# A change to a kernel

A Trainium2 kernel in Tile. Each change is traced through the code before it is run; then its result is given, and at the end why.

## The inputs

From the reference program:

~~~python
D_MODEL = 2048
BATCH = 1
SEQ = 256
DEPTH = 2
HEAD_DIM = 128
N_RET_HEADS = 6
N_ATT_HEADS = 6
N_GMLP_GROUPS = 4
RET_WIDTH = N_RET_HEADS * HEAD_DIM
ATT_WIDTH = N_ATT_HEADS * HEAD_DIM
GMLP_WIDTH = N_GMLP_GROUPS * HEAD_DIM
MIX_WIDTH = RET_WIDTH + ATT_WIDTH + GMLP_WIDTH
IN_SPLITS = (RET_WIDTH, RET_WIDTH, RET_WIDTH, RET_WIDTH,
             ATT_WIDTH, ATT_WIDTH, ATT_WIDTH,
             GMLP_WIDTH, GMLP_WIDTH)
IN_WIDTH = sum(IN_SPLITS)
RET_CHUNK = 128
ATT_BLOCK = 128
GMLP_CHUNK = 128
DILATED_PATTERNS = ((128, 1), (512, 4), (2048, 16))
D_FF = 5632
CONV_WIDTH = 3
ROPE_BASE = 10000.0
EPS = 1e-6
NEG_INF = -1e30
kernel_name = "hybrid_retention_dilated_gmlp_trunk"
_first_inputs = setup_inputs
_narrow_inputs = setup_inputs
~~~

The reference program's inputs, by name, type and shape:

~~~text
x: float32 [1, 256, 2048]
norm1_w: float32 [2, 2048]
w_in: float32 [2, 2048, 6400]
ret_norm_w: float32 [2, 768]
att_norm_w: float32 [2, 768]
gmlp_ln_w: float32 [2, 512]
gmlp_ws: float32 [2, 4, 128, 128]
gmlp_bs: float32 [2, 4, 128]
gmlp_out_w: float32 [2, 512]
w_out: float32 [2, 2048, 2048]
norm2_w: float32 [2, 2048]
w_up: float32 [2, 2048, 11264]
conv_w: float32 [2, 3, 11264]
conv_b: float32 [2, 11264]
w_down: float32 [2, 5632, 2048]
final_norm_w: float32 [2048]
~~~

## The kernel

This version passes the check below.

~~~python
from collections import deque
import concourse.bass as bass
import concourse.tile as tile
from concourse import mybir
from concourse.masks import make_identity
import concourse._compat as _compat
def _warn_once_fixed(msg, *args, **kwargs):
    kwargs.pop("level", None)
_compat.warn_once_per_call_stack = _warn_once_fixed
_compat.log.warn_once_per_call_stack = _warn_once_fixed
try:
    bass.log.warn_once_per_call_stack = _warn_once_fixed
except Exception:
    pass
F32 = mybir.dt.float32
F32R = mybir.dt.float32r
AF = mybir.ActivationFunctionType
ALU = mybir.AluOpType
AX = mybir.AxisListType
P = 128
D = 2048
S = 256
DEPTH = 2
H = 6
G = 4
DFF = 5632
NK = D // P
INW = 6400
UPW = 2 * DFF
NF = DFF // P
EPS = 1e-6
SCALE = P ** -0.5
RQ, RK, RV, RG, AQ, AK, AV, GU, GV = 0, 768, 1536, 2304, 3072, 3840, 4608, 5376, 5888
PIECE = 1024
PPC = 1
RAW = 5
CHUNK = PIECE * PPC
TOTAL = DEPTH * (D * INW + D * D + D * UPW + DFF * D) // P
NCHUNK = TOTAL // CHUNK
FFN_PARTS = ((0, 16), (16, 32), (32, 44))
C_N1 = 0
C_N2 = C_N1 + DEPTH * NK
C_MIX = C_N2 + DEPTH * NK
C_FN = C_MIX + DEPTH * NK
C_BS = C_FN + NK
C_CONV = C_BS + DEPTH * G
NPAR = C_CONV + DEPTH * 88 * 4
K_LC = 0
K_RM = K_LC + 384
K_COS = K_RM + H * 256
K_SIN = K_COS + 256
NCST = K_SIN + 256
MIX_ROWS = [768 + i * P for i in range(6)] + [1536 + i * P for i in range(4)] + [i * P for i in range(6)]
Q_ATT, Q_GM, Q_RET = 0, 6, 10
class Weights:
    def __init__(self, nc, stream, raw, hp, lp, ahead, step):
        self.nc, self.stream, self.raw, self.hp, self.lp = nc, stream, raw, hp, lp
        self.ahead, self.step = ahead, step
        self.plan = []
        self.pos = 0
        self.loaded = {}
        self.nload = 0
        self.parts = {}
        self.nsplit = 0
        self.npieces = TOTAL // PIECE
    def load(self, upto):
        while self.nload < min(upto, NCHUNK):
            c = self.nload
            t = self.raw.tile([P, CHUNK], F32, name=f"raw{c}", tag="raw")
            self.nc.sync.dma_start(t, self.stream[c])
            self.loaded[c] = t
            self.nload += 1
    def first(self, c, *between):
        t = self.raw.tile([P, CHUNK], F32, name=f"raw{c}", tag="raw")
        for i, load in enumerate(between):
            load()
            sl = slice(i * CHUNK // 2, (i + 1) * CHUNK // 2)
            self.nc.sync.dma_start(t[:, sl], self.stream[c][:, sl])
        self.loaded[c] = t
        self.nload += 1
    def split_hi(self, p, halves=(0, 1)):
        c = p // PPC
        self.load(c + 1)
        src = self.loaded[c][:, (p % PPC) * PIECE : (p % PPC + 1) * PIECE]
        if p not in self.parts:
            hi = self.hp.tile([P, PIECE], F32R, name=f"hi{p}", tag="hi")
            lo = self.lp.tile([P, PIECE], F32R, name=f"lo{p}", tag="lo")
            self.parts[p] = (hi, lo, src)
        hi = self.parts[p][0]
        for h in self._halves(p, halves):
            self.nc.scalar.activation(hi[:, h], src[:, h], AF.Copy)
    def _halves(self, p, halves):
        if len(halves) == 2 and p:
            return [slice(0, PIECE)]
        return [slice(i * PIECE // 2, (i + 1) * PIECE // 2) for i in halves]
    def split_lo(self, p, halves=(0, 1)):
        hi, lo, src = self.parts[p]
        for h in self._halves(p, halves):
            self.nc.vector.tensor_tensor(lo[:, h], src[:, h], hi[:, h].bitcast(F32), op=ALU.subtract)
        if p % PPC == PPC - 1 and 1 in halves:
            self.loaded.pop(p // PPC)
            if p >= 2:
                self.load(p // PPC + RAW + 1)
    def take(self, mat, l, row, col, width):
        p, off = divmod(self.pos, PIECE)
        if off == 0:
            new = list(range(self.nsplit, min(p + (self.ahead if p >= 8 else 2 if p else 1) + 1, self.npieces)))
            self.nsplit += len(new)
            if p < 8:
                for q in new:
                    self.split_hi(q)
                    self.split_lo(q)
                self.step(0)
                self.step(1)
            else:
                self.step(0)
                self.step(1)
                for q in new:
                    self.split_hi(q)
                    self.split_lo(q)
            self.parts.pop(p - 1, None)
        assert off + width <= PIECE
        self.plan.append((mat, l, row, col, width))
        self.pos += width
        hi, lo, _ = self.parts[p]
        return hi[:, off : off + width], lo[:, off : off + width]
def trunk_kernel(tc, x0, xt, stream, par, cst, wst, lnw, out):
    from contextlib import ExitStack
    nc = tc.nc
    V, A, T, GP = nc.vector, nc.scalar, nc.tensor, nc.gpsimd
    ctx = ExitStack()
    with ctx:
        E = ctx.enter_context
        def pool(name, bufs=1):
            return E(tc.tile_pool(name=name, bufs=bufs))
        cp, xp, pp, qp = pool("cst"), pool("xres"), pool("px"), pool("qx")
        wk, fw = pool("mix"), pool("ffn")
        raw, hp, lp = pool("raw", RAW), pool("hi", 4), pool("lo", 4)
        ps = E(tc.tile_pool(name="ps", bufs=4, space=bass.MemoryType.PSUM))
        E(tc.manual_schedule())
        ev, bg = deque(), deque()
        WIDTH = 3
        fast = [False]
        def advance(q, n):
            for g in list(q)[:n]:
                try:
                    next(g)
                except StopIteration:
                    q.remove(g); print("done", W.pos // PIECE, g.__name__) if q is bg and W.pos < 110*PIECE else None
        def step(part):
            if part == 0:
                advance(ev, len(ev))
            else:
                if fast[0]:
                    advance(ev, len(ev))
                advance(bg, WIDTH)
        def until(cond):
            n = 0
            while not cond():
                n += 1
                assert n < 100
                step(0)
                step(1)
        def run(g):
            ev.append(g)
        W = Weights(nc, stream, raw, hp, lp, 3, step)
        live = [0]
        def mm():
            until(lambda: live[0] < 4)
            live[0] += 1
            return ps.tile([P, 512], F32, name="mm", tag="mm")
        def mx():
            return ps.tile([P, 512], F32, name="mx", tag="mx")
        prm = cp.tile([P, NPAR], F32, name="prm")
        warm = cp.tile([P, 2], F32, name="warm")
        GP.memset(warm, 0.0)
        A.activation(warm, warm, AF.Copy)
        first = xp.tile([P, NK + 4 * S], F32, name="xg0", tag="xg0")
        XG = [first[:, NK:]] + [xp.tile([P, 4 * S], F32, name=f"xg{i}", tag=f"xg{i}") for i in range(1, 4)]
        X = [XG[j // 4][:, (j % 4) * S : (j % 4 + 1) * S] for j in range(NK)]
        h = NK + 2 * S
        W.first(0, lambda: nc.sync.dma_start(first[:, 0:h], x0[:, 0:h]), lambda: nc.sync.dma_start(first[:, h:], x0[:, h:]))
        nc.sync.dma_start(XG[1], xt[1])
        W.load(4)
        nc.sync.dma_start(XG[2], xt[2])
        nc.sync.dma_start(XG[3], xt[3])
        cs = cp.tile([P, NCST], F32, name="cs")
        ident = cp.tile([P, P], F32, name="ident")
        make_identity(nc, ident)
        ones = cp.tile([P, P], F32, name="ones")
        GP.memset(ones, 1.0)
        mhalf = cp.tile([P, 12], F32, name="mhalf")
        GP.memset(mhalf, -0.5)
        hs_bufs = [cp.tile([P, S + 2], F32, name=f"hs{i}") for i in range(4)]
        for t in hs_bufs:
            GP.memset(t[:, 0:2], 0.0)
        LC = cs[:, K_LC : K_LC + 384]
        COS = cs[:, K_COS : K_COS + 256]
        SIN = cs[:, K_SIN : K_SIN + 256]
        PX = [None] * NK
        QX = [None] * NK
        norm = {"n": 0}
        def pow_mhalf(dst, src, n, k):
            V.tensor_scalar(src, src, 1.0 / k, EPS, op0=ALU.mult, op1=ALU.add)
            GP.tensor_tensor(dst, src, mhalf[:, :n], op=ALU.pow)
        def split_hi(dst, src, w):
            A.activation(dst[:, 0:S], src, AF.Copy, scale=w)
        def split_lo(dst, src, w):
            V.scalar_tensor_tensor(dst[:, S : 2 * S], src, w, dst[:, 0:S].bitcast(F32),
                                   op0=ALU.mult, op1=ALU.subtract)
        def operand(j, wcol):
            w = first[:, j : j + 1] if wcol == C_N1 else prm[:, wcol + j : wcol + j + 1]
            p = pp.tile([P, 2 * S], F32R, name=f"p{j}", tag=f"p{j}")
            split_hi(p, X[j], w)
            yield
            split_lo(p, X[j], w)
            PX[j] = p
        def squares(j):
            if j == 0:
                norm["acc"] = cp.tile([P, S], F32, name="sqacc", tag="sqacc")
                norm["n"] = 0
                A.activation(norm["acc"], X[j], AF.Square)
            else:
                sq = temp()
                A.activation(sq, X[j], AF.Square)
                yield
                if j == NK - 1:
                    norm["end"] = sq
                else:
                    V.tensor_tensor(norm["acc"], norm["acc"], sq, op=ALU.add)
            norm["n"] += 1
        def weighted(m):
            A.activation(X[m], X[m], AF.Copy, scale=prm[:, C_FN + m : C_FN + m + 1])
            yield
        def both(*gens):
            gens = list(gens)
            while gens:
                for g in list(gens):
                    try:
                        next(g)
                    except StopIteration:
                        gens.remove(g)
                if gens:
                    yield
        def finish_norm(rot, final=False):
            while norm["n"] < NK:
                yield
            for _ in range(0 if final else 4 if W.pos < 10 * PIECE else 2):
                yield
            t = mx()
            for j in range(2):
                for i, part in enumerate((norm["acc"], norm["end"])):
                    T.matmul(t[:, j : j + 1], part[:, j * P : (j + 1) * P], ones[:, 0:1], start=i == 0, stop=i == 1)
            ms = cp.tile([P, 2], F32, name="ms", tag="ms")
            rcol = cp.tile([P, 2], F32, name="rcol", tag="rcol")
            V.tensor_scalar(ms, t[:, 0:2], 1.0 / D, EPS, op0=ALU.mult, op1=ALU.add)
            GP.tensor_tensor(rcol, ms, mhalf[:, 0:2], op=ALU.pow)
            diag = cp.tile([P, S], F32, name="diag", tag="diag")
            for j in range(2):
                V.tensor_scalar(diag[:, j * P : (j + 1) * P], ident, rcol[:, j : j + 1], None, op0=ALU.mult)
            yield
            t = mx()
            T.matmul(t[:, 0:S], ones, diag, start=True, stop=True)
            if final:
                rbc = t[:, 0:S]
            else:
                rbc = cp.tile([P, S], F32, name="rbc", tag="rbc")
                A.activation(rbc, t[:, 0:S], AF.Copy)
            norm["col"], norm["bc"] = rcol, rbc
            norm["ready"] = True
            if rot:
                for _ in range(12):
                    yield
                c = wk.tile([P, S], F32, name="cosr", tag="cosr")
                s = wk.tile([P, S], F32, name="sinr", tag="sinr")
                V.tensor_tensor(c, COS, rbc, op=ALU.mult)
                V.tensor_tensor(s, SIN, rbc, op=ALU.mult)
                norm["cos"], norm["sin"] = c, s
        def proj_t(mat, l, rows, cols, opnd, evac, lead):
            n = len(rows)
            groups = [list(range(lead))] + [[m] for m in range(lead, len(cols))]
            for g in groups:
                fast[0] = lead > 0 and W.pos > 0 and (len(g) > 1 or g[0] == len(cols) - 1)
                acc = {m: mm() for m in g}
                sz = 8 if len(g) > 1 else n
                for k0 in range(0, n, sz):
                    for m in g:
                        for k in range(k0, min(k0 + sz, n)):
                            x = opnd(k)
                            hi, lo = W.take(mat, l, rows[k], cols[m], P)
                            if k < n - 1:
                                T.matmul(acc[m], hi, x, start=k == 0, stop=False)
                                T.matmul(acc[m][:, 0:S], lo, x[:, 0:S], start=False, stop=False)
                            else:
                                T.matmul(acc[m][:, 0:S], lo, x[:, 0:S], start=False, stop=False)
                                T.matmul(acc[m], hi, x, start=False, stop=True)
                        if k == n - 1:
                            run(evac(m, acc[m]))
        def summed(acc, out):
            part = fw.tile([P, S], F32, name="part", tag="part", bufs=4)
            A.activation(part, acc[:, S : 2 * S], AF.Copy)
            yield
            V.tensor_tensor(out, acc[:, 0:S], part, op=ALU.add)
            live[0] -= 1
        def added(acc, out):
            part = fw.tile([P, S], F32, name="part", tag="part", bufs=4)
            A.activation(part, acc[:, S : 2 * S], AF.Copy)
            yield
            V.tensor_tensor(out, out, acc[:, 0:S], op=ALU.add)
            V.tensor_tensor(out, out, part, op=ALU.add)
            live[0] -= 1
        def temp():
            return fw.tile([P, S], F32, name="t", tag="t", bufs=4)
        def proj_n(mat, l, col, width, evac):
            acc = [mm(), mm()]
            for k in range(NK):
                x = PX[k]
                hi, lo = W.take(mat, l, k * P, col, width)
                for j in range(2):
                    o = acc[j][:, 0:width]
                    xh, xl = x[:, j * P : (j + 1) * P], x[:, S + j * P : S + (j + 1) * P]
                    T.matmul(o, xh, hi, start=k == 0, stop=False)
                    T.matmul(o, xh, lo, start=False, stop=False)
                    T.matmul(o, xl, hi, start=False, stop=k == NK - 1)
            for j in range(2):
                evac(j, acc[j][:, 0:width])
                live[0] -= 1
        def p_of(k):
            until(lambda: PX[k] is not None)
            return PX[k]
        def q_of(k):
            until(lambda: QX[k] is not None)
            return QX[k]
        def mixed_block(slot, l, src, c0):
            t = mx()
            for j in range(2):
                T.transpose(t[:, j * P : (j + 1) * P], src[j][:, c0 : c0 + P], ident)
            q = qp.tile([P, 2 * S], F32R, name=f"q{slot}", tag=f"q{slot}")
            w = prm[:, C_MIX + l * NK + slot : C_MIX + l * NK + slot + 1]
            yield
            split_hi(q, t[:, 0:S], w)
            yield
            split_lo(q, t[:, 0:S], w)
            QX[slot] = q
        def attention(h, qk, av, done):
            for _ in range(h if h < WIDTH else 0):
                yield
            t = mx()
            q, k = qk[h][:, 0:S], qk[h][:, S : 2 * S]
            T.matmul(t[:, 0:P], q[:, 0:P], k[:, 0:P], start=True, stop=True)
            T.matmul(t[:, P : 3 * P], q[:, P : 2 * P], k, start=True, stop=True)
            yield
            s = wk.tile([P, 384], F32, name="s", tag="s", bufs=3)
            V.scalar_tensor_tensor(s, t[:, 0:384], SCALE, LC, op0=ALU.mult, op1=ALU.add)
            nm = wk.tile([P, 2], F32, name="nm", tag="nm", bufs=3)
            V.tensor_reduce(nm[:, 0:1], s[:, 0:P], axis=AX.X, op=ALU.max, negate=True)
            V.tensor_reduce(nm[:, 1:2], s[:, P:384], axis=AX.X, op=ALU.max, negate=True)
            yield
            den = wk.tile([P, 2], F32, name="den", tag="den", bufs=3)
            A.activation(s[:, 0:P], s[:, 0:P], AF.Exp, bias=nm[:, 0:1], accum_out=den[:, 0:1])
            A.activation(s[:, P:384], s[:, P:384], AF.Exp, bias=nm[:, 1:2], accum_out=den[:, 1:2])
            yield
            V.reciprocal(den, den)
            t = mx()
            for i in range(3):
                T.transpose(t[:, i * P : (i + 1) * P], s[:, i * P : (i + 1) * P], ident)
            yield
            pt = wk.tile([P, 384], F32, name="pt", tag="pt", bufs=3)
            A.activation(pt, t[:, 0:384], AF.Copy)
            yield
            c = slice(h * P, (h + 1) * P)
            t = mx()
            T.matmul(t[:, 0:P], pt[:, 0:P], av[0][:, c], start=True, stop=True)
            T.matmul(t[:, P : 2 * P], pt[:, P : 2 * P], av[0][:, c], start=True, stop=False)
            T.matmul(t[:, P : 2 * P], pt[:, 2 * P : 384], av[1][:, c], start=False, stop=True)
            yield
            for j in range(2):
                A.activation(av[j][:, c], t[:, j * P : (j + 1) * P], AF.Copy, scale=den[:, j : j + 1])
            done.append(h)
        def attention_out(l, av, done):
            while len(done) < H:
                yield
            yield from row_norm(av, 768)
            for h in range(H):
                bg.append(mixed_block(Q_ATT + h, l, av, h * P))
        def row_norm(src, n):
            ss = wk.tile([P, 2], F32, name="ss", tag="ss", bufs=2)
            for j in range(2):
                junk = wk.tile([P, 768], F32, name="junk", tag="junk")
                A.activation(junk[:, 0:n], src[j][:, 0:n], AF.Square, accum_out=ss[:, j : j + 1])
            yield
            r = wk.tile([P, 2], F32, name="rr", tag="rr", bufs=2)
            pow_mhalf(r, ss, 2, n)
            yield
            for j in range(2):
                V.tensor_scalar(src[j][:, 0:n], src[j][:, 0:n], r[:, j : j + 1], None, op0=ALU.mult)
            yield
        def retention(h, qk, rv, scale):
            t = mx()
            q, k = qk[h][:, 0:S], qk[h][:, S : 2 * S]
            T.matmul(t[:, 0:S], k[:, 0:P], q, start=True, stop=True)
            T.matmul(t[:, S : S + P], k[:, P : 2 * P], q[:, P : 2 * P], start=True, stop=True)
            yield
            m = cs[:, K_RM + h * S : K_RM + (h + 1) * S]
            s = wk.tile([P, 384], F32, name="rs", tag="pt", bufs=3)
            V.tensor_tensor(s[:, 0:S], t[:, 0:S], m, op=ALU.mult)
            V.tensor_tensor(s[:, S : S + P], t[:, S : S + P], m[:, 0:P], op=ALU.mult)
            yield
            c = slice(h * P, (h + 1) * P)
            t = mx()
            T.matmul(t[:, 0:P], s[:, 0:P], rv[0][:, c], start=True, stop=True)
            T.matmul(t[:, P : 2 * P], s[:, P : 2 * P], rv[0][:, c], start=True, stop=False)
            T.matmul(t[:, P : 2 * P], s[:, 2 * P : 384], rv[1][:, c], start=False, stop=True)
            yield
            for j in range(2):
                V.tensor_copy(rv[j][:, c], t[:, j * P : (j + 1) * P])
            yield
            ss = wk.tile([P, 2], F32, name="rss", tag="rss", bufs=3)
            for j in range(2):
                junk = wk.tile([P, 768], F32, name="junk", tag="junk")
                A.activation(junk[:, 0:P], rv[j][:, c], AF.Square, accum_out=ss[:, j : j + 1])
            yield
            r = wk.tile([P, 2], F32, name=f"rr{h}", tag=f"rr{h}")
            pow_mhalf(r, ss, 2, P)
            yield
            scale[h] = r
        def ret_out(l, rv, rg, scale, h):
            while h not in scale:
                yield
            r = scale[h]
            c = slice(h * P, (h + 1) * P)
            for j in range(2):
                V.scalar_tensor_tensor(rv[j][:, c], rv[j][:, c], r[:, j : j + 1], rg[j][:, c],
                                       op0=ALU.mult, op1=ALU.mult)
            yield
            yield from mixed_block(Q_RET + h, l, rv, h * P)
        def gmlp_v(gv, vsum, lw, done):
            V.tensor_scalar(vsum, vsum, -1.0 / 512, None, op0=ALU.mult)
            for j in range(2):
                V.tensor_scalar(gv[j], gv[j], vsum[:, j : j + 1], None, op0=ALU.add)
            yield
            vs = wk.tile([P, 2], F32, name="vs", tag="vs")
            for j in range(2):
                junk = wk.tile([P, 768], F32, name="junk", tag="junk")
                A.activation(junk[:, 0:512], gv[j], AF.Square, accum_out=vs[:, j : j + 1])
            yield
            r = wk.tile([P, 2], F32, name="vr", tag="vr")
            pow_mhalf(r, vs, 2, 512)
            yield
            for j in range(2):
                V.scalar_tensor_tensor(gv[j], gv[j], r[:, j : j + 1], lw, op0=ALU.mult, op1=ALU.mult)
            yield
            done.append(0)
        def gmlp(l, gu, gv, ws, done):
            while not done:
                yield
            yield
            for j in range(2):
                t = mx()
                for g in range(G):
                    c = slice(g * P, (g + 1) * P)
                    T.matmul(t[:, c], ws[:, c], gv[j][:, c], start=True, stop=True)
                yield
                for g in range(G):
                    c = slice(g * P, (g + 1) * P)
                    b = C_BS + l * G + g
                    V.scalar_tensor_tensor(gu[j][:, c], t[:, c], prm[:, b : b + 1], gu[j][:, c],
                                           op0=ALU.add, op1=ALU.mult)
            yield from row_norm(gu, 512)
            for g in reversed(range(G)):
                bg.appendleft(mixed_block(Q_GM + g, l, gu, g * P))
        def first_operands(i, a=0, b=4):
            for j in range(4 * i + a, 4 * i + b):
                yield from operand(j, C_N1)
        def all_of(g):
            for _ in g:
                pass
        def later_operands():
            def sq(i):
                gens = [squares(j) for j in range(4 * i, 4 * i + 4)]
                for g in gens:
                    next(g, None)
                for g in gens:
                    all_of(g)
            sq(0)
            yield
            for i in (2, 3):
                all_of(first_operands(i))
            for i in (1, 2, 3):
                yield
                sq(i)
        def layer_params(l):
            ws = wk.tile([P, 512], F32, name="ws", tag="ws")
            lw = wk.tile([P, 512], F32, name="lw", tag="lw")
            norm["ws"], norm["lw"] = ws, lw
            for _ in range(8 if l == 0 else 1):
                yield
            if l == 0:
                nc.sync.dma_start(cs, cst)
                yield
                yield
                nc.sync.dma_start(prm, par)
                yield
                yield
            nc.sync.dma_start(ws, wst[l])
            nc.sync.dma_start(lw, lnw[l])
            GP.affine_select(ws, ws, pattern=[[0, G], [1, P]], compare_op=ALU.is_ge, fill=0.0, base=0,
                             channel_multiplier=-1)
        for i in range(2):
            all_of(first_operands(0, 2 * i, 2 * i + 2))
            W.split_hi(0, (i,))
            W.split_lo(0, (i,))
        W.nsplit = 1
        all_of(first_operands(1))
        run(later_operands())
        for l in range(DEPTH):
            run(layer_params(l))
            norm["ready"] = False
            bg.append(finish_norm(True))
            allrows = [k * P for k in range(NK)]
            QX[:] = [None] * NK
            def normed():
                while not norm["ready"]:
                    yield
            aqk, rqk = [None] * H, [None] * H
            def att_qk(m, acc):
                h, half = m // 2, m % 2
                if half == 0:
                    aqk[h] = qp.tile([P, 2 * S], F32, name=f"aqk{h}", tag=f"q{Q_ATT + h}")
                t = temp()
                yield from summed(acc, t)
                yield from normed()
                V.tensor_tensor(aqk[h][:, half * S : (half + 1) * S], t, norm["bc"], op=ALU.mult)
            proj_t("w_in", l, allrows, [c + h * P for h in range(H) for c in (AQ, AK)], p_of, att_qk, 4)
            fast[0] = False
            def col_evac(dst, c0, w, func, sums=None):
                def ev_n(j, acc):
                    until(lambda: norm["ready"])
                    kw = {} if sums is None else dict(accum_out=sums[:, j : j + 1])
                    A.activation(dst[j][:, c0 : c0 + w], acc, func, scale=norm["col"][:, j : j + 1], **kw)
                return ev_n
            def pair(name, w):
                return [wk.tile([P, w], F32, name=f"{name}{j}", tag=f"{name}{j}") for j in range(2)]
            av = pair("av", 768)
            for c0, w in ((0, 512), (512, 256)):
                proj_n("w_in", l, AV + c0, w, col_evac(av, c0, w, AF.Copy))
            adone = []
            for h in range(H):
                bg.append(attention(h, aqk, av, adone))
            bg.append(attention_out(l, av, adone))
            def ret_qk(m, acc):
                h, half = m // 2, m % 2
                if half == 0:
                    rqk[h] = qp.tile([P, 2 * S], F32, name=f"rqk{h}", tag=f"q{Q_RET + h}")
                o = rqk[h][:, half * S : (half + 1) * S]
                t = temp()
                yield from summed(acc, t)
                yield
                sw = wk.tile([P, S], F32, name="sw", tag="sw", bufs=2)
                A.activation(sw[0:64, :], t[64:128, :], AF.Copy)
                A.activation(sw[64:128, :], t[0:64, :], AF.Copy)
                V.tensor_tensor(o, t, norm["cos"], op=ALU.mult)
                yield
                V.tensor_tensor(sw, sw, norm["sin"], op=ALU.mult)
                V.tensor_tensor(o, o, sw, op=ALU.add)
            proj_t("w_in", l, allrows, [c + h * P for h in range(H) for c in (RQ, RK)], p_of, ret_qk, 0)
            rv = pair("rv", 768)
            for c0, w in ((0, 512), (512, 256)):
                proj_n("w_in", l, RV + c0, w, col_evac(rv, c0, w, AF.Copy))
            rscale = {}
            for h in range(H):
                bg.append(retention(h, rqk, rv, rscale))
            gv, gu = pair("gv", 512), pair("gu", 512)
            vsum = wk.tile([P, 2], F32, name="vsum", tag="vsum")
            proj_n("w_in", l, GV, 512, col_evac(gv, 0, 512, AF.Gelu_apprx_tanh, vsum))
            vdone = []
            bg.appendleft(gmlp_v(gv, vsum, norm["lw"], vdone))
            proj_n("w_in", l, GU, 512, col_evac(gu, 0, 512, AF.Gelu_apprx_tanh))
            bg.appendleft(gmlp(l, gu, gv, norm["ws"], vdone))
            rg = pair("rg", 768)
            for c0, w, heads in ((0, 512, range(0, 4)), (512, 256, range(4, 6))):
                proj_n("w_in", l, RG + c0, w, col_evac(rg, c0, w, AF.Silu))
                for h in heads:
                    bg.append(ret_out(l, rv, rg, rscale, h))
            def ev_out(wcol):
                def ev_x(m, acc):
                    yield from added(acc, X[m])
                    if wcol is not None:
                        yield
                        yield from both(squares(m), operand(m, wcol) if wcol >= 0 else weighted(m))
                return ev_x
            PX[:] = [None] * NK
            proj_t("w_out", l, MIX_ROWS, [m * P for m in range(NK)], q_of, ev_out(C_N2 + l * NK), 4)
            norm["ready"] = False
            bg.append(finish_norm(False))
            conv = C_CONV + l * 352
            def conv_col(ch, i):
                return prm[:, conv + ch * 4 + i : conv + ch * 4 + i + 1]
            hsn, an = [0], [0]
            A_TAGS = ("gu0", "gu1", "gv0", "gv1")
            def up_evac(f0):
                gate = {}
                def ev_up(m, acc):
                    f, val = f0 + m // 2, m % 2
                    ch = f + NF * val
                    t = temp()
                    yield from summed(acc, t)
                    yield from normed()
                    hs = hs_bufs[hsn[0] % len(hs_bufs)]
                    hsn[0] += 1
                    V.tensor_tensor(hs[:, 2 : S + 2], t, norm["bc"], op=ALU.mult)
                    yield
                    a = wk.tile([P, 512], F32, name="a", tag=A_TAGS[an[0] % 4])[:, 0:S]
                    an[0] += 1
                    A.activation(a, hs[:, 2 : S + 2], AF.Identity, scale=conv_col(ch, 2), bias=conv_col(ch, 3))
                    yield
                    V.scalar_tensor_tensor(a, hs[:, 1 : S + 1], conv_col(ch, 1), a, op0=ALU.mult, op1=ALU.add)
                    V.scalar_tensor_tensor(a, hs[:, 0:S], conv_col(ch, 0), a, op0=ALU.mult, op1=ALU.add)
                    yield
                    if val == 0:
                        A.activation(a, a, AF.Silu)
                        gate[f] = a
                        return
                    V.tensor_tensor(a, a, gate.pop(f), op=ALU.mult)
                    yield
                    q = qp.tile([P, 2 * S], F32R, name=f"q{f - f0}", tag=f"q{f - f0}")
                    A.activation(q[:, 0:S], a, AF.Copy)
                    yield
                    V.tensor_tensor(q[:, S : 2 * S], a, q[:, 0:S].bitcast(F32), op=ALU.subtract)
                    QX[f - f0] = q
                return ev_up
            for i, (f0, f1) in enumerate(FFN_PARTS):
                last = i == len(FFN_PARTS) - 1
                QX[:] = [None] * NK
                cols = [c for f in range(f0, f1) for c in (f * P, DFF + f * P)]
                proj_t("w_up", l, allrows, cols, p_of, up_evac(f0), 4)
                wcol = None
                if last:
                    PX[:] = [None] * NK
                    wcol = C_N1 + (l + 1) * NK if l < DEPTH - 1 else -1
                proj_t("w_down", l, [f * P for f in range(f0, f1)], [m * P for m in range(NK)], q_of, ev_out(wcol), 4)
        norm["ready"] = False
        bg.append(finish_norm(False, True))
        until(lambda: norm["ready"])
        bc = norm["bc"][:, None, :].to_broadcast([P, 2, S])
        for q in range(8):
            o = XG[q // 2][:, (q % 2) * 512 : (q % 2 + 1) * 512]
            ov = o.rearrange("p (a b) -> p a b", a=2)
            V.tensor_tensor(ov, ov, bc, op=ALU.mult)
            nc.sync.dma_start(out[q], o)
        assert W.pos == TOTAL
        return W.plan
def _constants():
    import numpy as np
    c = np.zeros((P, NCST), np.float32)
    i = np.arange(P)
    d = i[:, None] - i[None, :]
    def count(d):
        n = ((d >= 0) & (d <= 128)).astype(np.int64)
        n += (d >= 0) & (d % 4 == 0)
        n += (d >= 0) & (d % 16 == 0)
        return np.where(n > 0, np.log(np.maximum(n, 1).astype(np.float64)), -1e30)
    c[:, K_LC : K_LC + 128] = count(d)
    c[:, K_LC + 128 : K_LC + 256] = count(d + 128)
    c[:, K_LC + 256 : K_LC + 384] = count(d)
    for h in range(H):
        lg = np.log1p(-(2.0 ** (-5.0 - h)))
        e = (-d).astype(np.float64)
        t = np.where(e >= 0, np.exp(np.maximum(e, 0) * lg), 0.0) * SCALE
        f = np.exp((128 + e) * lg) * SCALE
        c[:, K_RM + h * 256 : K_RM + h * 256 + 128] = t
        c[:, K_RM + h * 256 + 128 : K_RM + (h + 1) * 256] = f
    half = P // 2
    inv = (np.float32(10000.0) ** (-np.arange(half, dtype=np.float32) / np.float32(half))).astype(np.float32)
    ang = np.arange(S, dtype=np.float32)[None, :] * inv[:, None]
    co, si = np.cos(ang), np.sin(ang)
    c[:, K_COS : K_COS + S] = np.concatenate([co, co], 0)
    c[:, K_SIN : K_SIN + S] = np.concatenate([-si, si], 0)
    return c
def _pack(inputs, plan):
    import numpy as np
    a = {k: np.asarray(inputs[k]) for k in inputs}
    f32 = np.float32
    stream = np.empty((P, TOTAL), f32)
    pos = 0
    for mat, l, row, col, w in plan:
        stream[:, pos : pos + w] = a[mat][l, row : row + P, col : col + w]
        pos += w
    stream = np.ascontiguousarray(stream.reshape(P, NCHUNK, CHUNK).transpose(1, 0, 2))
    par = np.empty((P, NPAR), f32)
    def col(v):
        return v.reshape(-1, P).T
    for l in range(DEPTH):
        par[:, C_N1 + l * NK : C_N1 + (l + 1) * NK] = col(a["norm1_w"][l])
        par[:, C_N2 + l * NK : C_N2 + (l + 1) * NK] = col(a["norm2_w"][l])
        mixw = np.concatenate([a["att_norm_w"][l], a["gmlp_out_w"][l], a["ret_norm_w"][l]])
        par[:, C_MIX + l * NK : C_MIX + (l + 1) * NK] = col(mixw)
        par[:, C_BS + l * G : C_BS + (l + 1) * G] = a["gmlp_bs"][l].T
        cv = np.concatenate([a["conv_w"][l], a["conv_b"][l][None]], 0)
        par[:, C_CONV + l * 352 : C_CONV + (l + 1) * 352] = cv.reshape(4, 88, P).transpose(2, 1, 0).reshape(P, 352)
    par[:, C_FN : C_FN + NK] = col(a["final_norm_w"])
    n1 = col(a["norm1_w"][0])
    xt = np.ascontiguousarray(a["x"][0].T.reshape(4, 4, P, S).transpose(0, 2, 1, 3).reshape(4, P, 4 * S))
    wst = np.ascontiguousarray(a["gmlp_ws"].transpose(0, 3, 1, 2).reshape(DEPTH, P, 512))
    lnw = np.ascontiguousarray(np.broadcast_to(a["gmlp_ln_w"][:, None, :], (DEPTH, P, 512)))
    x0 = np.concatenate([n1, xt[0]], 1)
    return {"x0": x0, "xt": xt, "stream": stream, "par": par, "cst": _constants(), "wst": wst, "lnw": lnw}
_SHAPES = {"x0": (P, NK + 4 * S), "xt": (4, P, 4 * S), "stream": (NCHUNK, P, CHUNK), "par": (P, NPAR), "cst": (P, NCST),
           "wst": (DEPTH, P, 512), "lnw": (DEPTH, P, 512)}
def kernel(**inputs):
    import numpy as np
    import concourse.bacc as bacc
    from concourse.bass_utils import run_bass_kernel_spmd
    nc = bacc.Bacc("TRN2", target_bir_lowering=False, num_devices=1)
    args = [nc.dram_tensor(f"in_{k}_dram", s, F32, kind="ExternalInput").ap() for k, s in _SHAPES.items()]
    args.append(nc.dram_tensor("out_0_dram", (8, P, 512), F32, kind="ExternalOutput").ap())
    with tile.TileContext(nc) as tc:
        plan = trunk_kernel(tc, *args)
    arrays = {f"in_{k}_dram": v for k, v in _pack(inputs, plan).items()}
    r = run_bass_kernel_spmd(nc, [arrays], core_ids=[0])
    y = r.results[0]["out_0_dram"].reshape(8, P, 2, S).transpose(3, 0, 2, 1)
    return np.ascontiguousarray(y).reshape(1, S, D)
~~~

## The check

Each version is built for the chip and then run in the instruction-level simulator with its race detector on. The run must end, and the outputs must be finite and agree with the reference within bounds. A version can fail by a data race, a semaphore race, a deadlock, NaN or inf, wrong values, a read of memory that it has not written, or a refusal by the build. The simulator fills memory that was never written with NaN and refuses most reads of bytes that still belong to an earlier tile. Tile gives a tile its slot at its first write; tiles of one tag take their slots in the order in which the code first writes them, while other ready work may be reordered; a deadlock over slots is found when the kernel is built. The race detector takes semaphore waits and drains, with what follows from them, as order. Queue order serves between TensorE's matmuls and transposes, except in the row-tile case below; on another engine it does not order a compute instruction's write after an earlier compute instruction's read, whatever the distance. It also counts as data races, when nothing orders them, two engines on one PSUM bank and 32-partition quadrant, reads included; two matmuls from different row tiles of one tiling mode into one bank and quadrant; and two Pool instructions in which different Q7 cores both read or both write the same 16 partitions, the cores being counted from each operand's start partition. A wait on an engine's compute instruction covers its earlier compute instructions. Most reads of SBUF or PSUM bytes last written under another tensor's name are refused, padding included.

## Change 1, to the kernel above

~~~diff
--- before.py
+++ after.py
@@ -139,7 +139,7 @@
         ps = E(tc.tile_pool(name="ps", bufs=4, space=bass.MemoryType.PSUM))
         E(tc.manual_schedule())
         ev, bg = deque(), deque()
-        WIDTH = 3
+        WIDTH = 4
         fast = [False]
         def advance(q, n):
             for g in list(q)[:n]:
@@ -339,7 +339,6 @@
             w = prm[:, C_MIX + l * NK + slot : C_MIX + l * NK + slot + 1]
             yield
             split_hi(q, t[:, 0:S], w)
-            yield
             split_lo(q, t[:, 0:S], w)
             QX[slot] = q
         def attention(h, qk, av, done):
~~~

### Trace

1. Hunk 1 sets `WIDTH` from 3 to 4. It feeds `advance(bg, WIDTH)` and the stagger `range(h if h < WIDTH else 0)` in `attention`. Tags concerned: `s`, `nm`, `den`, `pt` (`bufs=3`), `rss`, `junk`, and PSUM `mx` (4 slots). Hunk 2 drops one `yield` in `mixed_block` between `split_hi` and `split_lo`; it touches `q{slot}`, one `mx` tile and `QX[slot]`.

2. Hunk 2 first: is the low part still ordered after the high part? `split_hi` writes `dst[:, 0:S]` on ScalarE and `split_lo` reads it on VectorE as `in1`. Different engines on a Tile tile get a generated semaphore, whatever the generator steps. Both engines read the same `mx` bank: the Trainium skill's page "PSUM — Partial Sum Buffer" says reads against reads collide too. The VectorE read cannot start before ScalarE's instruction completes, since it consumes that output, so the bank is not shared in time. `QX[slot] = q` follows both writes. This closes.

3. Hunk 2, slots: the `mx` tile now spans one generator boundary after its transposes instead of two. Its life gets shorter, so it adds no slot demand by itself.

4. Hunk 1, the entry state. `bg.append(attention(h, aqk, av, adone))` runs for h = 0..5, followed by `attention_out`. Is `finish_norm(True)` still in `bg`? The QK projection consumes 12*16*128/1024 = 24 pieces and the V projection 16*768/1024 = 12 pieces, each giving one background step. `finish_norm` needs its few waits, two computing steps and 12 rotation yields, so it ends before step 36. The window is then heads 0, 1, 2, 3.

5. Timeline by background step, with t = 0 the first. Head h < 4 yields h times, so its body starts at t = h. Body: +0 scores into `mx`; +1 `s` and `nm`; +2 `den` with both Exp; +3 reciprocal and transposes; +4 `pt`; +5 output matmuls; +6 the `av` write with `scale=den[:, j : j + 1]`, then the end.

6. Does `s` overrun three slots? Head h holds it from h+1 to h+3. Head 3 first writes it at t = 4; head 0's transposes, its last reads, were issued at t = 3. `s` fits. `nm` lasts from h+1 to h+2 and fits. `pt` lasts from h+4 to h+5 and fits.

7. Does `mx` overrun four? Uses are +0/+1, +3/+4 and +5/+6. At t = 5 head 0 takes its third tile, head 1 reads its second, and head 2 takes its second; head 3 holds none. At t = 6 head 0 releases, head 1 takes one, head 2 reads, head 3 takes one. At most three are live. It fits.

8. Does `den` fit? Head h holds it from h+2 to h+6. Head 0: t = 2 to 6. Head 1: t = 3 to 7. Head 2: t = 4 to 8. Head 3 first writes `den` at t = 5, through `A.activation(s[:, 0:P], ..., accum_out=den[:, 0:1])`. All three slots are held; the oldest, head 0's, has its last read at t = 6, in `A.activation(av[j][:, c], ..., scale=den[:, j : j + 1])`.

9. Both instructions are on ScalarE. Head 3's Exp is issued at t = 5 and needs head 0's slot; head 0's scaled copy is issued behind it at t = 6. Could the scheduler lift the copy forward? The kernel enters `tc.manual_schedule()`, whose printed use is to keep the written order, and `mm()` first drains evacuations through `until(lambda: live[0] < 4)`, which is needed only when emission order binds. ScalarE's queue is strict FIFO. The Exp therefore waits for a release that sits behind it, a cycle.

10. Was it absent at width 3? Head 3 entered only after head 0 had ended at t = 6, so three `den` tiles were the maximum. The new stagger spaces starts by one step, but `den` spans five, so staggering does not rescue four heads.

11. Remaining places: `retention` has no stagger. Four heads would each write `rss` (`bufs=3`) in one step, with the readers in `pow_mhalf` one step later, and four `pt` tiles would be written before the next step's matmuls. Where four retention heads share the window, the same kind of cycle arises, later in program order. No new operand or space growth appears.

12. Weighing: hunk 2 is harmless. The fault met first is the fourth `den` tile in layer 0's attention, on the fixed ScalarE order; the build should report a slot deadlock. The only doubt is whether manual scheduling leaves room for reordering. Forecast: deadlock.

Verdict before the run: it deadlocks (chance of passing: 7 in 100).

### Result

The version deadlocked.

~~~text
DeadlockException: Deadlock detected!
Tile den_1342 (needed by I-1343, InstActivation from kernel.py::359) is waiting for a slot of tag 'den' (without tag= or offset=, a tile's tag is its name) of pool 'mix' (bufs=3); all of that tag's slots are held by den_1211, den_1250, den_1298.
Tile raw49_1349 (needed by I-1350, InstDMACopy from kernel.py::70) is waiting for a slot of tag 'raw' of pool 'raw' (bufs=5); all of that tag's slots are held by raw44_1158, raw45_1188, raw46_1226, raw47_1265, raw48_1310.
If the tiles on a line above must be live at the same time, raise bufs= for their tag or give some of them another tag.
  line 716, in kernel: with tile.TileContext(nc) as tc:
~~~

## Trying a fix

Step 8 found this: `den_1342` is head 3's tile, and `den_1211`, `den_1250`, `den_1298` are those of heads 0 to 2; `WIDTH = 4` set it off. Attention needs four `den` slots. Step 11's `rss` and `pt` need head 3 one step later in `retention`.

~~~diff
--- before.py
+++ after.py
@@ -356,5 +356,5 @@
             V.tensor_reduce(nm[:, 1:2], s[:, P:384], axis=AX.X, op=ALU.max, negate=True)
             yield
-            den = wk.tile([P, 2], F32, name="den", tag="den", bufs=3)
+            den = wk.tile([P, 2], F32, name="den", tag="den", bufs=4)
             A.activation(s[:, 0:P], s[:, 0:P], AF.Exp, bias=nm[:, 0:1], accum_out=den[:, 0:1])
             A.activation(s[:, P:384], s[:, P:384], AF.Exp, bias=nm[:, 1:2], accum_out=den[:, 1:2])
@@ -396,4 +396,6 @@
             yield
         def retention(h, qk, rv, scale):
+            if h == 3:
+                yield
             t = mx()
             q, k = qk[h][:, 0:S], qk[h][:, S : 2 * S]
~~~

At most four heads share the window, so four `den` slots suffice. Delayed `retention` head 3 first writes `pt` and `rss` after head 0's last reads are emitted. Each background generator holds at most one `mx` tile, and the recounted schedule never pushes a holder out of the window. SBUF comes to about 212,768 bytes per partition of about 212,800, with 32 of them new. The risk is that narrow margin or a miscounted step; a pass is likely. Chance of passing: 88 in 100.

The patched version passed the check.

The pass confirms that `den` with `bufs=4` and the delayed head 3 build and run together; no run tested either hunk alone, so the need for the `retention` delay is not proven. The patched version was not run on a chip. The patch cures the fault, keeping `WIDTH = 4` and the dropped `yield`. It gives up one background step of overlap for `retention` head 3 and a little SBUF. The code shows no other place to mend.

## Why change 1 failed

The deciding rule comes from the message and from the code's order, which `manual_schedule()` keeps: under it, a first write that waits for a slot cannot be freed by a read queued behind it on the same engine. With `WIDTH = 3`, head 3 entered only at step 7 and wrote `den` at step 9, after head 0's read at step 6. The `raw49` line likely follows, since the `split_hi` of piece 44 is also behind the blocked Exp.

On a chip. The build stops while the instructions are being ordered, so no program exists and nothing reaches a chip.

The trace in hindsight. Steps 8 and 9 decided it, and both hold. Step 9 inferred from the kernel's own use that `manual_schedule()` keeps the written order; the reported deadlock supports this. Step 2's finding on the dropped `yield` is supported, since the patched version keeps that edit. Step 11's retention cycles were not run: the patched version delays head 3 there. The `rss` cycle is likely, because VectorE's `split_lo` in between waits for ScalarE work behind the blocked Square. The `pt` cycle is less sure, as its last readers are TensorE matmuls that stand behind projection matmuls on pieces already split.

To carry over. When a change lets more generators run interleaved under `manual_schedule()`, count for each of their tags the steps from first write to last read against `bufs`, and check whether the freeing read is emitted behind the waiting write on the same engine, or on another engine depends on work that is. A one-step stagger does not protect a tile that lives five steps, but it can protect one that is read for the last time one step after its first write.
